# A change to a kernel

A Trainium2 kernel in raw Bass. Each change is traced through the code before it is run; then its result is given, and at the end why.

## The inputs

From the reference program:

~~~python
D_MODEL = 1024
BATCH = 1
SEQ = 512
DEPTH = 2
DEC_BATCH = 8
DEC_SEQ = 1
PAST_LEN = 256
PAGE_SIZE = 128
N_MIXERS = 2
N_RET_LAYERS = (DEPTH + N_MIXERS - 1) // N_MIXERS
N_DSA_LAYERS = DEPTH // N_MIXERS
ALPHA = (2.0 * DEPTH) ** 0.25
BETA = (8.0 * DEPTH) ** -0.25
LN_EPS = 1e-5
RET_HEADS = 4
RET_DK = 256
RET_DV = 512
RET_QK = RET_HEADS * RET_DK
RET_V = RET_HEADS * RET_DV
RET_IN = 2 * RET_QK + 2 * RET_V
RET_CHUNK = 128
RET_ANGLE_BASE = 10000.0
GN_EPS = 1e-6
DSA_HEADS = 8
DSA_KV_HEADS = 2
DSA_HEAD_DIM = 128
DSA_GROUP = DSA_HEADS // DSA_KV_HEADS
DSA_Q = DSA_HEADS * DSA_HEAD_DIM
DSA_KV = DSA_KV_HEADS * DSA_HEAD_DIM
IDX_HEADS = 16
IDX_DIM = 64
DSA_TOPK = 256
Q_BLOCK = 128
ROPE_THETA = 500000.0
ROT_DIM = DSA_HEAD_DIM // 4
IDX_ROT_DIM = IDX_DIM // 4
DSA_SPLITS = [DSA_Q, DSA_Q + DSA_KV, DSA_Q + 2 * DSA_KV,
              DSA_Q + 2 * DSA_KV + IDX_HEADS * IDX_DIM,
              DSA_Q + 2 * DSA_KV + IDX_HEADS * IDX_DIM + IDX_DIM]
N_GROUPS = 4
~~~

The reference program's inputs, by name, type and shape:

~~~text
x_prompt: float32 [1, 512, 1024]
x_sample: float32 [8, 1, 1024]
state_ret: float32 [1, 8, 4, 256, 512]
cache_k: float32 [1, 20, 128, 2, 128]
cache_v: float32 [1, 20, 128, 2, 128]
cache_kidx: float32 [1, 20, 128, 64]
page_table: int32 [8, 2]
c_prompt: float32 [1, 1024]
c_sample: float32 [8, 1024]
w_mod: float32 [2, 1024, 6144]
b_mod: float32 [2, 6144]
ln1_g: float32 [2, 1024]
ln1_b: float32 [2, 1024]
ln2_g: float32 [2, 1024]
ln2_b: float32 [2, 1024]
w_in_ret: float32 [1, 1024, 6144]
gn_ret_g: float32 [1, 2048]
w_out_ret: float32 [1, 2048, 1024]
w_in_dsa: float32 [1, 1024, 2640]
w_out_dsa: float32 [1, 1024, 1024]
w_router: float32 [1024, 16]
b_router: float32 [16]
w_gate: float32 [2, 16, 1024, 512]
w_up: float32 [2, 16, 1024, 512]
w_down: float32 [2, 16, 512, 1024]
~~~

## The kernel

This version passes the check below. Parts that the changes do not touch are left out, as marked.

~~~python
import math
from contextlib import ExitStack
import numpy as np
import concourse.bass as bass
from concourse import mybir
F32 = mybir.dt.float32
BF16 = mybir.dt.bfloat16
I32 = mybir.dt.int32
F32R = mybir.dt.float32r
ALU = mybir.AluOpType
ACT = mybir.ActivationFunctionType
AX = mybir.AxisListType
P = 128
D = 1024
KD = D // P
SEQ, DEC = 512, 8
NT = SEQ // P
TOK = SEQ + DEC
TILES = NT + 1
# ... lines 20 to 22 left out
NB = 512
RH, RDK, RDV = 4, 256, 512
# ... lines 25 to 38 left out
NE, NG, EPG = 16, 4, 4
FE = 512
MAXB = -(-TOK // P)
ITEMS = 24
# ... lines 43 to 54 left out
def constants():
# ... lines 56 to 106 left out
    tok = np.zeros((P, TILES), np.int32)
# ... lines 108 to 113 left out
def trunk(nc, A, O):
    ctx = ExitStack()
    with ctx:
        sems = {}
        def S(name):
            if name not in sems:
                sems[name] = ctx.enter_context(nc.semaphore(name))
            return sems[name]
        def sb(name, shape, dt=F32):
            return ctx.enter_context(nc.sbuf_tensor(name, shape, dt))
        def dram(name, shape, dt=F32):
            return nc.dram_tensor(name, shape, dt, kind="Internal").ap()
# ... lines 126 to 133 stand in the diff
        RING = sb("RING", [P, 3, KD * NB])
        MWORDS = 21504
        M_AT = nc.sbuf_base
# ... lines 137 to 140 left out
        rotc = sb("rotc", [P, 2, TILES, P])
        tok = sb("tok", [P, TILES], I32)
        zero_i = sb("zero_i", [P, ITEMS], I32)
# ... lines 144 to 150 left out
        gates = sb("gates", [P, 2, TILES])
# ... lines 152 to 158 stand in the diff
        ptab = sb("ptab", [1, DEC * NPG], I32)
        def C(name, r=P):
            o, w = _cols[name]
            return cst[0:r, o:o + w]
        def view(off, *shape, r=P, region=None):
            n = int(np.prod(shape))
            assert off + n <= MWORDS
            v = M[0:r, off:off + n]
            if len(shape) == 1:
                return v
            names = "abcd"[:len(shape)]
            return v.rearrange(f"p ({' '.join(names)}) -> p {' '.join(names)}",
                               **{k: s for k, s in zip(names[1:], shape[1:])})
# ... lines 172 to 197 left out
        for i, (key, _) in enumerate(stream):
            brought[i % 3] += 16 * N_LOADS.get(key[0], 1)
            place[key] = (i, i % 3, brought[i % 3])
        def slot(key, k=KD, n=NB):
            return RING[:, place[key][1], 0:k * n].rearrange("p (k n) -> p k n", n=n)
        def wait_slot(eng, key):
            eng.wait_ge(S(f"ring_full{place[key][1]}"), place[key][2])
# ... lines 205 to 211 stand in the diff
        CSIL = view(D, D, r=DEC + 1)
        BMOD = view(2 * D, 6 * D, r=DEC + 1)
        MODV = view(8 * D, 6 * D, r=DEC + 1)
# ... lines 215 to 225 left out
        V = view(o, TILES, 2 * NB)
        o += TILES * 2 * NB
        RT, T1, RO = view(o, NB), view(o + NB, NB), view(o + 2 * NB, NB)
# ... lines 229 to 234 stand in the diff
        gnmv = sb("gnmv", [P, 2, TILES, 2])
        gnsd = sb("gnsd", [P, 2, TILES])
        gnrs = sb("gnrs", [P, 2, TILES])
        EPT = {0: RT, 2: view(0, NB)}
# ... lines 239 to 277 left out
        KIBT = [view(o, LS), view(o + LS, LS)]
        o += 2 * LS
        assert o <= MWORDS, o
        o = 0
# ... lines 282 to 287 stand in the diff
        PTS = sb("PTS", [P, KVH, NPG, DEC * GRP])
        PNW = sb("PNW", [DEC, KVH, DEC * GRP])
        DG = sb("DG", [DEC * GRP, KVH, DEC * GRP])
        def over(name, shape, dt, base, words):
            return nc.alloc_sbuf_tensor_at(name, shape, dt, offset=base + 4 * words)
        WH = over("WH", [P, SPLIT, 4, NB], F32R, M_AT, 0)
        WL = over("WL", [P, SPLIT, 4, NB], F32R, M_AT, SPLIT * UW)
# ... lines 295 to 301 stand in the diff
        AE = view(o, FE)
        o += FE
        ATH = over("ATH", [P, 2, FE // P, P], F32R, M_AT, o)
# ... lines 305 to 311 stand in the diff
        ro = [2 * SPLIT * UW + 2 * D]
        def rview(*shape):
            ro[0] += int(np.prod(shape))
            assert ro[0] <= MWORDS
            return view(ro[0] - int(np.prod(shape)), *shape)
        LG, PR, KEY, EQ, S1, S2, PM, DST = [rview(TILES, NE) for _ in range(8)]
# ... lines 318 to 345 stand in the diff
            def kpn(w, at, n):
                return w.rearrange("(k p) n -> p k n", p=P)[:, :, at:at + n]
            def wait_free(i):
                if i >= 3:
                    for name, v in stream[i - 3][1]:
                        sp.wait_ge(S(name), v)
            def load(key):
                i, s, _ = place[key]
# ... lines 354 to 356 left out
                if kind == "state":
                    _, hp, b2 = key
# ... lines 359 to 367 left out
                elif kind in ("v", "g"):
                    at = {"v": 2 * RH * RDK, "g": 2 * RH * RDK + RH * RDV}[kind]
# ... lines 370 to 378 left out
                sp.dma_start(dst, src).then_inc(S(f"ring_full{s}"), 16)
            def load_pages(key):
                i, s, _ = place[(key,)]
# ... lines 382 to 395 left out
            def load_unit(l, e, unit, s):
                _, w, h = unit
                src = A[w][l, e].rearrange("o (k p) n -> p (o k) n", p=P)
                src = src[:, :, h * NB:(h + 1) * NB] if w == "w_down" else src[:, 4 * h:4 * h + 4, :]
                sp.dma_start(raw(s), src).then_inc(S(f"raw_in{s}"), 16)
            def moe_loads(l):
# ... lines 402 to 427 stand in the diff
                        load_pages(key[0])
                    else:
                        load(key)
            sp.dma_start(ptab[0:1, :], A["page_table"].rearrange("(o b) j -> o (b j)", o=1)).then_inc(S("ptab_in"), 16)
            sp.wait_ge(S("ptab_in"), 16)
# ... lines 433 to 436 left out
            for name, v in out_waits:
                sp.wait_ge(S(name), v)
        @block.tensor
        def _(pe):
            def transposes(dst, srcs, sem):
                for d_, s_ in zip(dst, srcs):
                    r = s_.shape[0]
                    last = pe.transpose(d_, s_, ident[0:r, 0:r])
                last.then_inc(S(sem), 1)
# ... lines 446 to 494 left out
            item = 0
# ... lines 496 to 597 left out
            pe.wait_ge(S("ret_ev"), item)
            out_product(0, YT, 2)
            def experts(l):
# ... lines 601 to 609 left out
                for t in range(TILES + 1):
                    for t2 in range(min(t, TILES - 1) + 1):
                        last = pe.matmul(bank[1][:, t * NE:(t + 1) * NE], bf_cum[:, 0 if t2 == t else 1, :], mb[:, t2, :],
                                         start=t2 == 0, stop=t2 == min(t, TILES - 1))
                last.then_inc(S(f"rank_mm{l}"), 1)
                if l == 0:
# ... lines 616 to 670 stand in the diff
            def turn_d():
# ... lines 672 to 805 left out
        def _(act):
            def vectors(m, n, parts, sample):
                l, half = divmod(m, 2)
                for i, p_ in parts:
                    at = (3 * half + p_) * D
                    act.dma_start(BC[:, i, :], mod_d[l, DEC:DEC + 1, at:at + D].to_broadcast([P, D])).then_inc(S(n), 16)
                    act.dma_start(SC[:, i, :], mod_d[l, 0:DEC, at:at + D]).then_inc(S(n), 16)
            def modulated(m):
# ... lines 814 to 819 left out
                for t in range(TILES):
                    R = rows(t)
                    for g in range(2):
                        act.wait_ge(S("ht_ps"), 2 * TILES * m + 2 * t + g + 1)
                        act.activation(HT[:, 4 * g:4 * g + 4, cols(t)],
                                       bank[6 + g][:, 0:4 * R].rearrange("p (q r) -> p q r", r=R),
                                       ACT.Copy).then_inc(S("ht_ev"), 1)
            def closing(m):
                l, half = divmod(m, 2)
                vectors(m, "ep_in", ((0, 2),), True)
                for i, w in ((1, ("ln1_g", "ln2_g")[half]), (2, ("ln1_b", "ln2_b")[half])):
                    act.dma_start(BC[:, i, :], A[w][l:l + 1, :].to_broadcast([P, D])).then_inc(S("ep_in"), 16)
            def roots(m):
                act.wait_ge(S("ln_var"), 1 * m + 1)
                act.activation(lnsd[:, :], lnmv[:, :, 1], ACT.Sqrt, bias=C("lneps"), scale=1.0).then_inc(S("ln_sd"), 1)
            act.dma_start(CROW[0:DEC, :], A["c_sample"]).then_inc(S("c_in"), 16)
            act.dma_start(CROW[DEC:DEC + 1, :], A["c_prompt"]).then_inc(S("c_in"), 16)
            act.dma_start(cst[:, :], A["cst"]).then_inc(S("cst_in"), 16)
            act.dma_start(BMOD[:, :], A["b_mod"][0:1, :].to_broadcast([DEC + 1, 6 * D]))\
                .then_inc(S("bmod_in"), 16)
            act.dma_start(rotc[:, :, :, :], A["rotc"]).then_inc(S("const_in"), 16)
            act.dma_start(tok[:, :], A["tok"]).then_inc(S("const_in"), 16)
            act.dma_start(wr[:, :, :], A["w_router"].rearrange("(k p) e -> p k e", p=P)).then_inc(S("const_in"), 16)
# ... lines 843 to 849 stand in the diff
            act.activation(CSIL[:, :], CROW[:, :], ACT.Silu).then_inc(S("c_silu"), 1)
            act.wait_ge(S("mod_ev"), 12)
            act.dma_start(mod_d[0], MODV[:, :]).then_inc(S("mod_st0"), 16)
            def mod1(part):
                for n in part:
                    act.wait_ge(S("mod_mm"), 12 + n + 1)
                    if n:
                        act.wait_ge(S("mod_st1"), 16 * n)
                    act.activation(MS1, bank[2 + n % 4][0:DEC + 1, :], ACT.Copy).then_inc(S("mod_ev"), 1)
            modulated(0)
            item = qk = yt = 0
            for hp in range(2):
# ... lines 862 to 865 left out
                act.dma_start(GNB, A["gn_ret_g"][0:1, hp * D:(hp + 1) * D].to_broadcast([P, D])).then_inc(S("gn_in"), 16)
                def take_qk():
# ... lines 868 to 872 left out
                    act.activation(dst[:, :, cols(t)], bank[2 + qk % 2][:, 0:4 * R].rearrange("p (q r) -> p q r", r=R),
                                   ACT.Copy).then_inc(S("qk_ev"), 1)
                    qk += 1
                for i in range(2 * TILES):
                    t = i % TILES
                    R = rows(t)
                    act.wait_ge(S("ret_mm"), item + 1)
# ... lines 880 to 927 left out
                for i in range(2 * TILES):
                    t = i % TILES
                    act.wait_ge(S("ret_mm"), item + 1)
# ... lines 931 to 933 left out
                    act.activation(SG[i % 2][0:rows(t), :], bank[item % 2][0:rows(t), :], ACT.Silu).then_inc(S("ret_ev"), 1)
# ... lines 935 to 942 left out
            def experts(l):
# ... lines 944 to 949 left out
                act.wait_ge(S(f"lg_sub{l}"), 1)
# ... lines 951 to 972 stand in the diff
                        used(u)
                        act.wait_ge(S("at_ps1" if j == 0 else "at_ps0"), i + 1 + j)
# ... lines 975 to 1004 stand in the diff
            def take_d(i):
# ... lines 1006 to 1009 left out
                if n == 5:
                    act.activation(KIT[:, cols(t)], bank[2 + i % 2][:, 0:R], ACT.Copy).then_inc(S("d_tev"), 1)
                else:
                    nq = dst.shape[1]
                    act.activation(dst[:, :, cols(t)], bank[2 + i % 2][:, 0:nq * R].rearrange("p (q r) -> p q r", r=R),
                                   ACT.Copy).then_inc(S("d_tev"), 1)
            for i in range(6 * TILES):
# ... lines 1017 to 1023 left out
                act.activation(dst, bank[i % 2][0:R, 0:w], ACT.Copy).then_inc(S("d_ev"), 1)
# ... lines 1025 to 1060 left out
            for b in range(DEC):
# ... lines 1062 to 1064 left out
                act.activation(KIBT[b % 2][:, 0:PAST], bank[0][:, 0:PAST], ACT.Copy).then_inc(S("ki_ev"), 1)
                for n in range(KVH):
                    act.wait_ge(S("kk_t"), 2 * b + n + 1)
                    act.activation(KBT[:, b, n, 0:PAST], bank[1 + n][:, 0:PAST], ACT.Copy).then_inc(S("kk_ev"), 1)
# ... lines 1069 to 1079 left out
            for n in range(KVH):
# ... lines 1081 to 1083 left out
                act.activation(PNW[:, n, :], bank[4 + n][0:DEC, 0:r], ACT.Copy).then_inc(S("s_ptev"), 1)
# ... lines 1085 to 1095 left out
                dst = O["y_prompt"][0, t * P:(t + 1) * P, :] if t < NT else O["y_sample"].rearrange("b t d -> (b t) d")
                act.dma_start(dst, X[0:rows(t), t, :]).then_inc(S("y_out"), 16)
# ... lines 1098 to 1110 stand in the diff
                for hh in range(2):
                    h = 2 * hp + hh
# ... lines 1113 to 1121 left out
            def mod1(part):
                for n in part:
# ... lines 1124 to 1132 left out
                    pool.dma_start(mod_d[1][:, n * NB:(n + 1) * NB], MS1).then_inc(S("mod_st1"), 16)
            def experts(l):
# ... lines 1135 to 1138 left out
                for t in range(TILES):
                    pool.wait_ge(S("hn"), TILES * m + t + 1)
                    pool.dma_start(h_d[cols(t), :], HN[t % 2][0:rows(t), :]).then_inc(S(f"h_st{t % 2}"), 16)
# ... lines 1142 to 1145 left out
                for k in range(2):
                    for t in range(TILES):
                        R = rows(t)
                        pool.indirect_dma_start(out=slot_d, out_offset=bass.IndirectOffsetOnAxis(ap=dest_i[0:R, k, t:t + 1], axis=0),
# ... lines 1150 to 1170 stand in the diff
                for t in range(TILES):
# ... lines 1172 to 1174 left out
                    for k in range(2):
                        pool.indirect_dma_start(out=YG[t % 2][k][0:R, :], out_offset=None, in_=y_d,
                                                in_offset=bass.IndirectOffsetOnAxis(ap=dest_c[0:R, k, t:t + 1], axis=0))\
                            .then_inc(S(f"yg_in{t % 2}"), 16)
            experts(0)
            for t in range(TILES):
                R = rows(t)
                pool.wait_ge(S("d_rot"), 2 * TILES + t + 1)
                for src, name in ((KV[0:R, t, 0:KVH * HD], "k"), (KV[0:R, t, KVH * HD:], "v")):
# ... lines 1184 to 1192 left out
        def _(dve):
            TS, TT, STT = dve.tensor_scalar, dve.tensor_tensor, dve.scalar_tensor_tensor
            def modulated(m):
                dve.wait_ge(S("bc_in"), 64 * m + 64)
                for t in range(TILES):
# ... lines 1198 to 1205 left out
                    TT(HN[t % 2][0:R, :], HN[t % 2][0:R, :], sh, ALU.add).then_inc(S("hn"), 1)
            def norm(m):
# ... lines 1208 to 1225 left out
                for t in range(TILES):
                    TT(X[0:rows(t), t, :], X[0:rows(t), t, :], BC[0:rows(t), 2, :], ALU.add).then_inc(S("x_rdy"), 1)
# ... lines 1228 to 1242 left out
            for j in range(2):
                for name in ("a_rdy", "y_ev_d", "at_lo"):
                    dve.engine_nop().then_inc(S(f"{name}{j}"), 1)
            dve.engine_nop().then_inc(S("lo_rdy"), UNIT0)
            dve.memset(gnmv[:, :, :, :], 1.0)
            dve.memset(lnmv[:, :, :], 1.0)
            dve.memset(gates[:, :, :], 0.0)
            dve.memset(qmask[:, :, :, :], 0.0)
            dve.memset(QM[:, :, :, :], 0.0)
            dve.memset(WM[:, :, :, :], 0.0)
            dve.wait_ge(S("cst_in"), 16)
            dve.tensor_copy(bf_cum[:, 0, :], C("cum"))
            dve.tensor_copy(bf_cum[:, 1, :], C("ones"))
            dve.drain()
# ... lines 1257 to 1259 left out
            for n in range(12):
                dve.wait_ge(S("mod_mm"), n + 1)
                one = 1.0 if n in (2, 3, 8, 9) else 0.0
                STT(MODV[:, n * NB:(n + 1) * NB], bank[n % 2][0:DEC + 1, :], one, BMOD[:, n * NB:(n + 1) * NB],
                    ALU.add, ALU.add).then_inc(S("mod_ev"), 1)
# ... lines 1265 to 1268 left out
            for hp in range(2):
# ... lines 1270 to 1339 left out
                dve.engine_nop().then_inc(S("gn_var"), 1)
# ... lines 1341 to 1353 left out
                    TT(vv, vv, SG[i % 2][0:R, :], ALU.mult).then_inc(S("y_rdy"), 1)
# ... lines 1355 to 1360 stand in the diff
                pl = bank[0][:, 0:TILES * NE].rearrange("p (t e) -> p t e", e=NE)
                b4 = br[:, :].rearrange("p (o e) -> p o e", o=1)
                TT(LG[:, 0:NT, :], pl[:, 0:NT, :], b4.to_broadcast([P, NT, NE]), ALU.add)
                TT(LG[0:DEC, NT, :], pl[0:DEC, NT, :], br[0:DEC, :], ALU.add)
# ... lines 1365 to 1368 left out
                TT(LG, LG, sp3(r1), ALU.subtract).then_inc(S(f"lg_sub{l}"), 1)
# ... lines 1370 to 1431 left out
                TT(mb[:, :, :], EQ, va, ALU.mult).then_inc(S(f"marks{l}"), 1)
# ... lines 1433 to 1442 left out
                TS(nbk, nbk, -1.0, 0.0, ALU.add, ALU.max)
                D_()
                dve.tensor_tensor_scan(cum, C("ones")[:, 0:NE], nbk, 0.0, ALU.mult, ALU.add)
                D_()
# ... lines 1447 to 1462 stand in the diff
                    D_()
                    dve.tensor_reduce(r1, EQ, AX.X, ALU.add)
                    D_()
                    dve.tensor_copy(dest_i[:, k, :], r1)
# ... lines 1467 to 1477 left out
                PW = (ITEMS - NE) // 2
                b2 = big.rearrange("p i e -> p (i e)")[:, 0:PW]
                TT(b2, C("pair")[:, 0:PW], cum[:, NE - 1:NE].to_broadcast([P, PW]), ALU.is_lt)
# ... lines 1481 to 1487 stand in the diff
                dve.engine_nop().then_inc(S(f"tables{l}"), 1)
            def experts(l):
                m = 2 * l + 1
# ... lines 1491 to 1510 stand in the diff
                        dve.wait_ge(S(f"sg{j}"), i + 1)
                        used(u)
# ... lines 1513 to 1539 stand in the diff
                    y1, y2 = (YG[t % 2][k][0:R, :] for k in range(2))
# ... lines 1541 to 1548 left out
                    STT(X[0:R, t, :], X[0:R, t, :], ALPHA, y1, ALU.mult, ALU.add).then_inc(S(f"cmb{l}"), 1)
# ... lines 1550 to 1580 left out
            for t in range(NT):
# ... lines 1582 to 1603 left out
                def normed(h):
# ... lines 1605 to 1608 left out
                    TS(E[a % 2][:, 0:L], E[a % 2][:, 0:L], ersum[:, a % 2:a % 2 + 1], None, ALU.mult).then_inc(S("p_rdy"), 1)
                for s in range(QH + 1):
                    if s < QH:
# ... lines 1612 to 1619 left out
                        TS(nbias[:, a % 2:a % 2 + 1], mx[:, a % 2:a % 2 + 1], -(HD ** -0.5), None, ALU.mult)\
                            .then_inc(S("nb_rdy"), 1)
                    if s:
                        normed(s - 1)
            dve.wait_ge(S("ot_ev"), NT * QH)
            dve.wait_ge(S("w_t"), 1)
            for b in range(DEC):
                dve.tensor_copy(WM[:, :, b, b], bank[0][0:DEC, 0:2 * DEC].rearrange("p (c b) -> p c b", c=2)[:, :, b])
                for n in range(KVH):
                    dve.tensor_copy(QM[:, b, n, b * GRP:(b + 1) * GRP], DQT[:, n * GRP:(n + 1) * GRP, SEQ + b])
            dve.drain()
            dve.engine_nop().then_inc(S("wm_rdy"), 1)
# ... lines 1632 to 1645 left out
            TS(BIS, SCS, -2.0e38, NEG, ALU.is_gt, ALU.mult).then_inc(S("s_bias"), 1)
            r = DEC * GRP
            for n in range(KVH):
# ... lines 1649 to 1653 left out
                TS(nbias[0:r, n:n + 1], mx[0:r, n:n + 1], -(HD ** -0.5), None, ALU.mult).then_inc(S("s_nb"), 1)
            for n in range(KVH):
# ... lines 1656 to 1660 left out
                TS(DG[:, n, :], ident[0:r, 0:r], PS[n][:, PAST:LS], None, ALU.mult).then_inc(S("s_p"), 1)
# ... lines 1662 to 1667 left out
def kernel(**inputs):
# ... lines 1669 to 1671 left out
    cst, rotc, tok = constants()
# ... lines 1673 to 1681 left out
~~~

## The check

Each version is built for the chip and then run in the instruction-level simulator with its race detector on. The run must end, and the outputs must be finite and agree with the reference within bounds. A version can fail by a data race, a semaphore race, a deadlock, NaN or inf, wrong values, a read of memory that it has not written, or a refusal by the build. The simulator fills memory that was never written with NaN and refuses most reads of bytes that still belong to an earlier tile.

## Change 1, to the kernel above

~~~diff
--- before.py
+++ after.py
@@ -126,8 +126,9 @@
         bank = [ctx.enter_context(nc.psum_tensor(f"bank{i}", [P, NB], F32)) for i in range(8)]
         mod_d = dram("mod_d", (DEPTH, DEC + 1, 6 * D))
         h_d = dram("h_d", (TOK, D))
-        slot_d = dram("slot_d", (ITEMS * P, 1), I32)
-        y_d = dram("y_d", (ITEMS * P, D))
+        slot_d = dram("slot_d", (P * ITEMS, 1), I32)
+        y_d = dram("y_d", (P * ITEMS, D))
+        y_items = y_d.rearrange("(p i) d -> p i d", i=ITEMS)
         X = sb("X", [P, TILES, D])
         HT_AT = nc.sbuf_base
         HT = sb("HT", [P, KD, TOK])
@@ -152,7 +153,7 @@
         dest_i = sb("dest_i", [P, 2, TILES], I32)
         eid_i = sb("eid_i", [P, ITEMS + 2], I32)
         np_i = sb("np_i", [P, DEPTH], I32)
-        slot_i = sb("slot_i", [P, 2], I32)
+        slot_i = sb("slot_i", [P, ITEMS], I32)
         slot_c = sb("slot_c", [P, 2], I32)
         dest_c = sb("dest_c", [P, 2, TILES], I32)
         primer = sb("primer", [P, 2], I32)
@@ -205,7 +206,7 @@
         tiles_of = [(TILES + 1) // 2, TILES // 2]
         UNITS = [(j, w, h) for j, w in ((0, "w_gate"), (0, "w_up"), (1, "w_gate"), (1, "w_up"), (0, "w_down"),
                                         (1, "w_down")) for h in range(2)]
-        RAW, SPLIT, AHEAD = 6, 4, 4
+        RAW, SPLIT = 6, 4
         UW = 4 * NB
         UNIT0 = 8
         CROW = view(0, D, r=DEC + 1)
@@ -229,6 +230,7 @@
         SG = [RT, T1]
         GNB = BC[:, 0, :]
         STATE = BC[:, 1:3, :].rearrange("p h (j v) -> p h j v", j=2)
+        ATT_AT = -(-nc.sbuf_base // 32) * 32
         att = sb("att", [P, 2, P])
         qmask = sb("qmask", [P, DEC, 4, DEC])
         gnst = sb("gnst", [P, TILES, 6])
@@ -282,6 +284,7 @@
         RLS = [view(0, 2, LS, r=DEC), view(2 * LS, 2, LS, r=DEC)]
         SCS, BIS = view(4 * LS, LS, r=DEC), view(5 * LS, LS, r=DEC)
         assert 6 * LS <= 3 * NB + 256
+        QM_AT = -(-nc.sbuf_base // 32) * 32
         QM = sb("QM", [P, DEC, KVH, DEC * GRP])
         WM = sb("WM", [DEC, 2, DEC, DEC])
         PS = [sb(f"PS{n}", [DEC * GRP, LS]) for n in range(KVH)]
@@ -295,7 +298,7 @@
         HGH = over("HGH", [P, 2, KD, P], F32R, HT_AT, 0)
         HGL = over("HGL", [P, 2, KD, P], F32R, HT_AT, 2 * D)
         o = 2 * SPLIT * UW
-        HG = view(o, D)
+        HG = [view(o, D), rotc[:, :, :, :].rearrange("p a t d -> p (a t d)")[:, 0:D]]
         o += D
         SGE = view(o, FE)
         o += FE
@@ -305,7 +308,7 @@
         o += 2 * FE
         ATL = over("ATL", [P, 2, FE // P, P], F32R, M_AT, o)
         o += 2 * FE
-        Y = view(o, D)
+        Y = [view(o, D), over("Y1", [P, D], F32, QM_AT, 0)]
         o += D
         assert o <= MWORDS, o
         HN = [view(2 * SPLIT * UW, D), view(2 * SPLIT * UW + D, D)]
@@ -318,28 +321,24 @@
         PAIRS = rview(TILES * NG, 6)
         GS, GK, GQ = [rview(TILES, NG) for _ in range(3)]
         r1, r2, r3, r4 = [rview(TILES) for _ in range(4)]
-        cntv, nbk, cum, sta, thr = [rview(NE) for _ in range(5)]
+        cntv, nbk, cum, sta = [rview(NE) for _ in range(4)]
         big = rview(ITEMS - NE + 2, NE)
         itf = rview(ITEMS - NE + 2)
-        mb = sb("mb", [P, TILES, NE], BF16)
+        mb = over("mb", [P, TILES, NE], BF16, ATT_AT, 0)
         YG = [[view((2 * b + k) * D, D) for k in range(2)] for b in range(2)]
         EPM = view(4 * D, D)
         out_waits = [("rp_st", 16 * RH), *[(f"state_st{s}", 32 * state_uses[s]) for s in range(3)], ("kv_st", 16 * 3 * TILES), ("y_out", 16 * TILES)]
-        def pairs(eng, l):
-            first = 0
-            for k in range(l):
-                first = first + eng.value_load(np_i[0:1, k:k + 1], min_val=1, max_val=ITEMS // 2)
-            return first, eng.value_load(np_i[0:1, l:l + 1], min_val=1, max_val=ITEMS // 2)
-        def raw(s):
-            return RING[:, :, :].rearrange("p a w -> p (a w)")[:, s * UW:(s + 1) * UW].rearrange("p (k n) -> p k n", n=NB)
-        def raw_count(l, first, k, u):
-            s = u % RAW
-            return ((first + k) * 2 + ((1 if s < AHEAD else 0) * l + u // RAW + 1)) * 16
         def pairs_before(eng, l):
             first = 0
             for k in range(l):
-                first = first + eng.value_load(np_i[0:1, k:k + 1], min_val=1, max_val=ITEMS // 2)
+                first = first + (eng.value_load(np_i[0:1, k:k + 1], min_val=NE // 2 - 1, max_val=ITEMS // 2 - 1) + 1)
             return first
+        def pairs(eng, l):
+            return pairs_before(eng, l), eng.value_load(np_i[0:1, l:l + 1], min_val=NE // 2 - 1, max_val=ITEMS // 2 - 1)
+        def raw(s):
+            return RING[:, :, :].rearrange("p a w -> p (a w)")[:, s * UW:(s + 1) * UW].rearrange("p (k n) -> p k n", n=NB)
+        def raw_count(i, u):
+            return (i * (len(UNITS) // RAW) + u // RAW + 1) * 16
         block = ctx.enter_context(nc.Block())
         @block.sync
         def _(sp):
@@ -402,26 +401,25 @@
                 last = N_FIRST if l == 0 else len(stream)
                 for i in range(last, last + 3):
                     wait_free(i)
-                for u in range(AHEAD):
+                for u in range(RAW):
                     load_unit(l, slice(UNITS[u][0], UNITS[u][0] + 1), UNITS[u], u)
                 sp.wait_ge(S(f"tables{l}"), 1)
-                sp.wait_ge(S(f"scattered{l}"), 16 * 2 * TILES)
-                first, count = pairs(sp, l)
-                with sp.Fori(0, count) as k:
-                    i = first + k
-                    for j in range(2):
-                        sp.wait_ge(S(f"slots_used{j}"), i + 1)
-                        sp.dma_start(slot_i[:, j:j + 1], slot_d[bass.ds((k * 2 + j) * P, P), :])\
-                            .then_inc(S(f"slots_in{j}"), 16)
-                    for u in range(AHEAD, AHEAD + len(UNITS)):
+                first, last = pairs(sp, l)
+                def pair(k, upto):
+                    item = None
+                    for u in range(RAW, upto):
                         unit = UNITS[u % len(UNITS)]
-                        if u in (AHEAD, 6, 8, 10, len(UNITS), len(UNITS) + 2) or unit[2] == 0:
-                            at = k * 2 + unit[0] + 2 * (u // len(UNITS))
+                        if item != (unit[0], u // len(UNITS)):
+                            item = (unit[0], u // len(UNITS))
+                            at = k * 2 + item[0] + 2 * item[1]
                             e = sp.value_load(eid_i[0:1, bass.ds(at, 1)], min_val=0, max_val=NE - 1)
-                        sp.wait_ge(S("lo_rdy"), i * len(UNITS) + (AHEAD * l + UNIT0 + u - RAW + 1))
+                        sp.wait_ge(S("lo_rdy"), (first + k) * len(UNITS) + (UNIT0 + u - RAW + 1))
                         load_unit(l, bass.ds(e, 1), unit, u % RAW)
+                with sp.Fori(0, last) as k:
+                    pair(k, RAW + len(UNITS))
+                pair(last, len(UNITS))
                 if l == 0:
-                    sp.wait_ge(S("lo_rdy"), (first + count) * len(UNITS) + AHEAD + UNIT0)
+                    sp.wait_ge(S("lo_rdy"), (first + last) * len(UNITS) + (len(UNITS) + UNIT0))
             def loads(part):
                 for key, _ in part:
                     if key[0].endswith("pg"):
@@ -616,55 +614,56 @@
                     mod1(range(8, 12))
                     pe.wait_ge(S("mod_ev"), 24)
                 pe.wait_ge(S(f"tables{l}"), 1)
-                first, count = pairs(pe, l)
-                with pe.Fori(0, count) as k:
-                    i = first + k
-                    def split_mm(out, xh, xl, u, sem_name, start, stop):
-                        pe.wait_ge(S("lo_rdy"), i * len(UNITS) + (AHEAD * l + UNIT0 + u + 1))
+                first, last = pairs(pe, l)
+                def turn_rows(j, i):
+                    pe.wait_ge(S(f"rows_in{j}"), (i + 1) * 16)
+                    pe.wait_ge(S(f"at_lo{j}"), i + 1)
+                    for g in range(2):
+                        transposes([bank[2 * j + g][:, q * P:(q + 1) * P] for q in range(4)],
+                                   [HG[j][:, (4 * g + q) * P:(4 * g + q + 1) * P] for q in range(4)], f"hg_ps{j}")
+                def pair(i, end):
+                    def split_mm(out, xh, xl, u, start, stop):
+                        pe.wait_ge(S("lo_rdy"), i * len(UNITS) + (UNIT0 + u + 1))
                         for c in range(4):
                             for n, (x_, w_) in enumerate(((xh, WH), (xh, WL), (xl, WH))):
-                                last = pe.matmul(out, x_[:, c, :], w_[:, u % SPLIT, c, :], start=start and c == n == 0,
+                                done = pe.matmul(out, x_[:, c, :], w_[:, u % SPLIT, c, :], start=start and c == n == 0,
                                                  stop=stop and c == 3 and n == 2)
-                        last.then_inc(S(sem_name), 1)
-                    def turn_rows(j):
-                        pe.wait_ge(S(f"rows_in{j}"), (i + 1) * 16)
-                        if j == 0:
-                            pe.wait_ge(S("at_lo0"), i + 1)
-                            pe.wait_ge(S("y_ev_d0"), i + 1)
-                        else:
-                            pe.wait_ge(S("y_ev_a0"), i + 1)
-                            pe.wait_ge(S("at_lo1"), i + 1)
-                        for g in range(2):
-                            transposes([bank[2 * j + g][:, q * P:(q + 1) * P] for q in range(4)],
-                                       [HG[:, (4 * g + q) * P:(4 * g + q + 1) * P] for q in range(4)], f"hg_ps{j}")
+                        done.then_inc(S("unit_used"), 1)
                     def up(j, c, u):
                         for h in range(2):
                             split_mm(bank[4 + 2 * j + c][:, :], HGH[:, j, 4 * h:4 * h + 4, :], HGL[:, j, 4 * h:4 * h + 4, :],
-                                     u + h, "unit_used", h == 0, h == 1)
+                                     u + h, h == 0, h == 1)
                     def turn_a(j):
                         pe.wait_ge(S(f"a_rdy{j}"), i + 2)
-                        transposes([bank[3 * j][:, q * P:(q + 1) * P] for q in range(4)],
+                        transposes([bank[2 * j][:, q * P:(q + 1) * P] for q in range(4)],
                                    [AE[:, q * P:(q + 1) * P] for q in range(4)], f"at_ps{j}")
-                    def down(j, u):
-                        pe.wait_ge(S(f"at_lo{j}"), i + 2)
-                        for h in range(2):
-                            split_mm(bank[(1, 4)[j] + h][:, :], ATH[:, j, :, :], ATL[:, j, :, :], u + h, "unit_used",
-                                     True, True)
-                    turn_rows(0)
+                    def down(j, h, u):
+                        split_mm(bank[4 + 2 * j + h][:, :], ATH[:, j, :, :], ATL[:, j, :, :], u, True, True)
                     pe.wait_ge(S("hg_lo0"), 2 * (i + 1))
+                    pe.wait_ge(S("y_ev_d0"), i + 1)
+                    up(0, 0, 0)
+                    turn_rows(1, i)
+                    pe.wait_ge(S("y_ev_a0"), i + 1)
+                    up(0, 1, 2)
+                    pe.wait_ge(S("hg_lo1"), 2 * (i + 1))
                     pe.wait_ge(S("y_ev_d1"), i + 1)
-                    up(0, 0, 0)
-                    pe.wait_ge(S("y_ev_a1"), i + 1)
-                    up(0, 1, 2)
-                    turn_rows(1)
-                    pe.wait_ge(S("hg_lo1"), 2 * (i + 1))
-                    pe.wait_ge(S("a_rdy1"), i + 1)
                     up(1, 0, 4)
                     turn_a(0)
+                    pe.wait_ge(S("y_ev_a1"), i + 1)
                     up(1, 1, 6)
-                    down(0, 8)
+                    pe.wait_ge(S("at_lo0"), i + 2)
+                    down(0, 0, 8)
                     turn_a(1)
-                    down(1, 10)
+                    down(0, 1, 9)
+                    if not end:
+                        turn_rows(0, i + 1)
+                    pe.wait_ge(S("at_lo1"), i + 2)
+                    down(1, 0, 10)
+                    down(1, 1, 11)
+                turn_rows(0, first)
+                with pe.Fori(0, last) as k:
+                    pair(first + k, False)
+                pair(first + last, True)
             experts(0)
             modulated(2)
             dt = 0
@@ -843,7 +842,6 @@
             act.dma_start(br[:, :], A["b_router"].rearrange("(o e) -> o e", o=1).to_broadcast([P, NE])).then_inc(S("const_in"), 16)
             act.dma_start(X[:, 0:NT, :], A["x_prompt"][0].rearrange("(t p) d -> p t d", p=P)).then_inc(S("x_in"), 16)
             act.dma_start(X[0:DEC, NT, :], A["x_sample"].rearrange("b t d -> (b t) d")).then_inc(S("x_in"), 16)
-            act.dma_start(primer[:, :], A["tok"][:, 0:2]).then_inc(S("y_st"), 16)
             act.wait_ge(S("c_in"), 32)
             for j in range(2):
                 act.nop().then_inc(S(f"y_ev_a{j}"), 1)
@@ -951,22 +949,21 @@
                 act.activation(PR, LG, ACT.Exp).then_inc(S(f"lg_exp{l}"), 1)
                 if l == 0:
                     mod1(range(6, 12))
-                def high(i, k, first, u):
-                    act.wait_ge(S(f"raw_in{u % RAW}"), raw_count(l, first, k, u))
+                def high(i, u):
+                    act.wait_ge(S(f"raw_in{u % RAW}"), raw_count(i, u))
                     act.wait_ge(S("unit_used"), i * len(UNITS) + (UNIT0 + u - SPLIT + 1))
                     act.activation(WH[:, u % SPLIT, :, :], raw(u % RAW), ACT.Copy).then_inc(S("hi_rdy"), 1)
                 first = pairs_before(act, l)
-                for u in range(AHEAD):
-                    high(first, 0, first, u)
+                for u in range(SPLIT):
+                    high(first, u)
                 act.wait_ge(S(f"tables{l}"), 1)
-                first, count = pairs(act, l)
-                with act.Fori(0, count) as k:
-                    i = first + k
-                    def take_rows(j):
-                        for g in range(2):
-                            act.wait_ge(S(f"hg_ps{j}"), 2 * i + g + 3)
-                            act.activation(HGH[:, j, 4 * g:4 * g + 4, :], bank[2 * j + g][:, :].rearrange("p (q r) -> p q r", r=P),
-                                           ACT.Copy).then_inc(S(f"hg_hi{j}"), 1)
+                first, last = pairs(act, l)
+                def take_rows(j, i):
+                    for g in range(2):
+                        act.wait_ge(S(f"hg_ps{j}"), 2 * i + (g + 3))
+                        act.activation(HGH[:, j, 4 * g:4 * g + 4, :], bank[2 * j + g][:, :].rearrange("p (q r) -> p q r", r=P),
+                                       ACT.Copy).then_inc(S(f"hg_hi{j}"), 1)
+                def pair(i, end):
                     def used(u):
                         act.wait_ge(S("unit_used"), i * len(UNITS) + (UNIT0 + u + 1))
                     def gate(j, u):
@@ -975,30 +972,33 @@
                         act.activation(SGE, bank[4 + 2 * j][:, :], ACT.Silu).then_inc(S(f"sg{j}"), 1)
                     def take_a(j):
                         act.wait_ge(S(f"at_ps{j}"), i + 2)
-                        act.activation(ATH[:, j, :, :], bank[3 * j][:, :].rearrange("p (q r) -> p q r", r=P), ACT.Copy)\
+                        act.activation(ATH[:, j, :, :], bank[2 * j][:, :].rearrange("p (q r) -> p q r", r=P), ACT.Copy)\
                             .then_inc(S(f"at_hi{j}"), 1)
                     def take_y(j, u):
                         used(u)
-                        act.wait_ge(S("y_st"), (i * 2 + j + 1) * 16)
-                        act.activation(Y[:, NB:D], bank[(1, 4)[j] + 1][:, :], ACT.Copy).then_inc(S(f"y_ev_a{j}"), 1)
-                        act.wait_ge(S(f"y_ev_d{j}"), i + 2)
-                        act.wait_ge(S(f"y_ev_a{j}"), i + 2)
-                        act.dma_start(y_d[bass.ds((k * 2 + j) * P, P), :], Y).then_inc(S("y_st"), 16)
-                    take_rows(0)
-                    for u in range(AHEAD, AHEAD + len(UNITS)):
-                        high(i, k, first, u)
+                        act.wait_ge(S(f"y_st{j}"), (i + 1) * 16)
+                        act.activation(Y[j][:, NB:D], bank[5 + 2 * j][:, :], ACT.Copy).then_inc(S(f"y_ev_a{j}"), 1)
+                    for u in range(SPLIT, SPLIT + len(UNITS)):
+                        if not end or u < len(UNITS):
+                            high(i, u)
                         if u == 5:
+                            take_rows(1, i)
                             gate(0, 1)
-                        if u == 7:
-                            take_rows(1)
                         if u == 9:
                             gate(1, 5)
                             take_a(0)
+                        if u == 12:
+                            take_a(1)
                         if u == 13:
-                            take_a(1)
+                            if not end:
+                                take_rows(0, i + 1)
                             take_y(0, 9)
                         if u == 15:
                             take_y(1, 11)
+                take_rows(0, first)
+                with act.Fori(0, last) as k:
+                    pair(first + k, False)
+                pair(first + last, True)
                 roots(m)
             experts(0)
             modulated(2)
@@ -1098,13 +1098,13 @@
         @block.gpsimd
         def _(pool):
             for j in range(2):
-                pool.engine_nop().then_inc(S(f"slots_used{j}"), 1)
+                pool.dma_start(primer[j:j + 1, :], A["tok"][j:j + 1, 0:2]).then_inc(S(f"y_st{j}"), 16)
             nc.gpsimd.memset(zero_i[:, :], 0).then_inc(S("zeros"), 1)
             pool.wait_ge(S("c_t"), 1)
             zero_f = HT[:, 0:2, :].rearrange("p k t -> p (k t)")[:, 0:D]
             nc.gpsimd.memset(zero_f, 0.0).then_inc(S("zeros"), 1)
             pool.wait_ge(S("zeros"), 2)
-            pool.dma_start(y_d[NE * P:, :].rearrange("(i p) d -> p i d", p=P),
+            pool.dma_start(y_items[:, NE:, :],
                            zero_f.rearrange("p (o d) -> p o d", o=1).to_broadcast([P, ITEMS - NE, D])).then_inc(S("y_zero"), 16)
             pool.dma_start(slot_d.rearrange("(p i) o -> p (i o)", p=P), zero_i[:, :]).then_inc(S("slot_zero"), 16)
             for hp in range(2):
@@ -1150,21 +1150,36 @@
                                                 in_=tok[0:R, t:t + 1], in_offset=None).then_inc(S(f"scattered{l}"), 16)
                 if l == 0:
                     mod1(range(8, 12))
+                pool.wait_ge(S(f"scattered{l}"), 16 * 2 * TILES)
+                pool.dma_start(slot_i[:, :], slot_d.rearrange("(p i) o -> p (i o)", i=ITEMS)).then_inc(S("slots_in"), 16)
                 for par in range(2):
                     pool.wait_ge(S(f"h_st{par}"), 16 * (l + 1) * tiles_of[par])
-                first, count = pairs(pool, l)
-                with pool.Fori(0, count) as k:
-                    i = first + k
-                    for j in range(2):
-                        pool.wait_ge(S(f"slots_in{j}"), (i + 1) * 16)
-                        pool.wait_ge(S(f"hg_ps{1 - j}"), 2 * i + 2 + 2 * j)
-                        nc.gpsimd.tensor_tensor(slot_c[:, j:j + 1], slot_i[:, j:j + 1], zero_i[:, 0:1], ALU.add)\
-                            .then_inc(S(f"slots_used{j}"), 1)
-                        pool.drain()
-                        pool.indirect_dma_start(out=HG, out_offset=None, in_=h_d,
-                                                in_offset=bass.IndirectOffsetOnAxis(ap=slot_c[:, j:j + 1], axis=0))\
-                            .then_inc(S(f"rows_in{j}"), 16)
-                pool.wait_ge(S("y_st"), ((first + count) * 2 + 1) * 16)
+                pool.wait_ge(S("mod_st1"), 16 * 12)
+                pool.wait_ge(S("slots_in"), 16 * (l + 1))
+                first, last = pairs(pool, l)
+                def gather(j, k):
+                    pool.wait_ge(S(f"hg_ps{j}"), (first + k) * 2 + 2)
+                    nc.gpsimd.tensor_tensor(slot_c[:, j:j + 1], slot_i[:, bass.ds(k * 2 + j, 1)], zero_i[:, 0:1], ALU.add)
+                    pool.drain()
+                    pool.indirect_dma_start(out=HG[j], out_offset=None, in_=h_d,
+                                            in_offset=bass.IndirectOffsetOnAxis(ap=slot_c[:, j:j + 1], axis=0))\
+                        .then_inc(S(f"rows_in{j}"), 16)
+                def store(j, k):
+                    pool.wait_ge(S(f"y_ev_d{j}"), (first + k) + 2)
+                    pool.wait_ge(S(f"y_ev_a{j}"), (first + k) + 2)
+                    pool.dma_start(y_items[:, bass.ds(k * 2 + j, 1), :].rearrange("p o d -> p (o d)"), Y[j][:, :])\
+                        .then_inc(S(f"y_st{j}"), 16)
+                gather(0, 0)
+                gather(1, 0)
+                with pool.Fori(0, last) as k:
+                    gather(0, k + 1)
+                    gather(1, k + 1)
+                    store(0, k)
+                    store(1, k)
+                store(0, last)
+                store(1, last)
+                for j in range(2):
+                    pool.wait_ge(S(f"y_st{j}"), ((first + last) + 2) * 16)
                 nc.gpsimd.tensor_tensor(dest_c[:, :, :], dest_i[:, :, :],
                                         zero_i[:, 0:2 * TILES].rearrange("p (k t) -> p k t", k=2), ALU.add)
                 pool.drain()
@@ -1355,6 +1370,7 @@
             mixer_close(0)
             def route(l):
                 D_ = dve.drain
+                flat = lambda v: v.rearrange("p t e -> p (t e)")
                 dve.memset(LG, 0.0)
                 D_()
                 dve.wait_ge(S(f"lg_mm{l}"), TILES)
@@ -1447,16 +1463,18 @@
                 TT(sta, cum, nbk, ALU.subtract)
                 D_()
                 STT(sta, sta, float(NE - 1), C("e"), ALU.add, ALU.subtract)
-                D_()
                 rr = rk[:, 0:TILES, :]
-                TS(DST, rr, float(P), float(P), ALU.is_ge, ALU.mult)
-                D_()
-                TT(DST, DST, sta.rearrange("p (o e) -> p o e", o=1).to_broadcast([P, TILES, NE]), ALU.mult)
-                TS(thr, C("e"), float(P), None, ALU.mult)
-                D_()
-                TT(DST, DST, thr.rearrange("p (o e) -> p o e", o=1).to_broadcast([P, TILES, NE]), ALU.add)
-                D_()
-                TT(DST, DST, rr, ALU.add)
+                TS(KEY, rr, float(P), None, ALU.is_ge)
+                D_()
+                TT(EQ, KEY, sta.rearrange("p (o e) -> p o e", o=1).to_broadcast([P, TILES, NE]), ALU.mult)
+                for b_ in range(2, MAXB):
+                    STT(flat(KEY), bank[1][:, 0:TILES * NE], float(b_ * P), flat(KEY), ALU.is_ge, ALU.add)
+                    D_()
+                STT(flat(DST), bank[1][:, 0:TILES * NE], float(ITEMS), flat(EQ), ALU.mult, ALU.add)
+                D_()
+                STT(flat(DST), flat(KEY), float(1 - P * ITEMS), flat(DST), ALU.mult, ALU.add)
+                D_()
+                TT(DST, DST, C("e").rearrange("p (o e) -> p o e", o=1).to_broadcast([P, TILES, NE]), ALU.add)
                 D_()
                 for k, Sk in enumerate((S1, S2)):
                     TT(EQ, DST, Sk, ALU.mult)
@@ -1481,7 +1499,7 @@
                 D_()
                 dve.tensor_reduce(r1[:, 0:1], b2, AX.X, ALU.add)
                 D_()
-                TS(r1[:, 0:1], r1[:, 0:1], float(NE // 2), None, ALU.add)
+                TS(r1[:, 0:1], r1[:, 0:1], float(NE // 2 - 1), None, ALU.add)
                 D_()
                 dve.tensor_copy(np_i[:, l:l + 1], r1[:, 0:1])
                 D_()
@@ -1491,20 +1509,19 @@
                 modulated(m)
                 route(l)
                 def low(i, u):
-                    dve.wait_ge(S("hi_rdy"), i * len(UNITS) + (AHEAD * l + u + 1))
+                    dve.wait_ge(S("hi_rdy"), i * len(UNITS) + (u + 1))
                     TT(WL[:, u % SPLIT, :, :], raw(u % RAW), WH[:, u % SPLIT, :, :].bitcast(F32), ALU.subtract)\
                         .then_inc(S("lo_rdy"), 1)
                 first = pairs_before(dve, l)
-                for u in range(AHEAD):
+                for u in range(SPLIT):
                     low(first, u)
-                first, count = pairs(dve, l)
-                with dve.Fori(0, count) as k:
-                    i = first + k
-                    def take_rows(j):
-                        for g in range(2):
-                            dve.wait_ge(S(f"hg_hi{j}"), 2 * i + g + 1)
-                            TT(HGL[:, j, 4 * g:4 * g + 4, :], bank[2 * j + g][:, :].rearrange("p (q r) -> p q r", r=P),
-                               HGH[:, j, 4 * g:4 * g + 4, :].bitcast(F32), ALU.subtract).then_inc(S(f"hg_lo{j}"), 1)
+                first, last = pairs(dve, l)
+                def take_rows(j, i):
+                    for g in range(2):
+                        dve.wait_ge(S(f"hg_hi{j}"), 2 * i + (g + 1))
+                        TT(HGL[:, j, 4 * g:4 * g + 4, :], bank[2 * j + g][:, :].rearrange("p (q r) -> p q r", r=P),
+                           HGH[:, j, 4 * g:4 * g + 4, :].bitcast(F32), ALU.subtract).then_inc(S(f"hg_lo{j}"), 1)
+                def pair(i, end):
                     def used(u):
                         dve.wait_ge(S("unit_used"), i * len(UNITS) + (UNIT0 + u + 1))
                     def act_times_up(j, u):
@@ -1513,27 +1530,35 @@
                         TT(AE, SGE, bank[5 + 2 * j][:, :], ALU.mult).then_inc(S(f"a_rdy{j}"), 1)
                     def take_a(j):
                         dve.wait_ge(S(f"at_hi{j}"), i + 1)
-                        TT(ATL[:, j, :, :], bank[3 * j][:, :].rearrange("p (q r) -> p q r", r=P),
+                        TT(ATL[:, j, :, :], bank[2 * j][:, :].rearrange("p (q r) -> p q r", r=P),
                            ATH[:, j, :, :].bitcast(F32), ALU.subtract).then_inc(S(f"at_lo{j}"), 1)
                     def take_y(j, u):
                         used(u)
-                        dve.wait_ge(S("y_st"), (i * 2 + j + 1) * 16)
-                        dve.tensor_copy(Y[:, 0:NB], bank[(1, 4)[j]][:, :]).then_inc(S(f"y_ev_d{j}"), 1)
-                    take_rows(0)
-                    for u in range(AHEAD, AHEAD + len(UNITS)):
-                        low(i, u)
+                        dve.wait_ge(S(f"y_st{j}"), (i + 1) * 16)
+                        dve.tensor_copy(Y[j][:, 0:NB], bank[4 + 2 * j][:, :]).then_inc(S(f"y_ev_d{j}"), 1)
+                    for u in range(SPLIT, SPLIT + len(UNITS)):
                         if u == 7:
-                            take_rows(1)
                             act_times_up(0, 3)
+                        if u == 11:
+                            act_times_up(1, 7)
+                        if not end or u < len(UNITS):
+                            low(i, u)
+                        if u == 5:
+                            take_rows(1, i)
                         if u == 9:
                             take_a(0)
-                        if u == 11:
-                            act_times_up(1, 7)
+                        if u == 12:
+                            take_a(1)
                         if u == 13:
-                            take_a(1)
+                            if not end:
+                                take_rows(0, i + 1)
                             take_y(0, 9)
                         if u == 15:
                             take_y(1, 11)
+                take_rows(0, first)
+                with dve.Fori(0, last) as k:
+                    pair(first + k, False)
+                pair(first + last, True)
                 dve.wait_ge(S("ep_in"), 64 * m + 64)
                 for t in range(TILES):
                     R = rows(t)
~~~

### Trace

1. Hunks in order.
- DRAM: `slot_d`, `y_d` become partition-major, with a new view `y_items`.
- `slot_i` grows to [P, ITEMS].
- `AHEAD` goes; six raw units are preloaded.
- `ATT_AT` and `QM_AT` record addresses. `mb` is laid over `att`, `HG[1]` over `rotc`, `Y[1]` over `QM_AT`.
- `thr` goes; `np_i` now holds pairs minus one; `pairs` and `raw_count` are rewritten.
- SP, PE, ACT, DVE: the pair body is peeled for the last pair. Banks become 2j, 2j+1 for rows, 2j for A, 4+2j+h for the down product.
- Pool: primers on `y_st0/1`, one slot load, gathers a pair ahead, stores moved from ACT.
- Route: `DST` = p*ITEMS + item; the count loses 1.

2. Slot arithmetic. With rank r, b = floor(r/128), KEY counts thresholds 128 to 512 (MAXB = 5), so KEY = b. DST = 24r + [b≥1]·sta + b(1−3072) + e = 24(r−128b) + e + b + [b≥1]·sta. The old item was e + [b≥1]·sta + b, so this is the same item in the new layout. The removed drain after `sta` is covered: `TS(KEY, ...)` does not read `sta`, and a `D_()` follows before `TT(EQ, KEY, sta...)`. The first threshold STT reads KEY after that same drain, and later ones each follow a drain. Each STT has at most one PSUM input.

3. Counts. `last` is 7 to 11, `pairs_before` adds `+ 1`. Lows per layer: 4 + 12·last + 8 = 12·(last+1), so `i * len(UNITS)` holds in layer 1 without the old AHEAD term. SP: u=6 waits lo_rdy ≥ 12i+9, which is unit 0 lowered with the initial 8. `raw_count(0, 13)` = (0+2+1)·16 = 48, the third load of slot 1. `pair(last, len(UNITS))` brings units 6 to 11 only. The six preloads match experts 0 and 1 (u=4,5 are j=1 gate).

4. Does the PE/ACT/DVE order deadlock? Pair 0: PE runs up(0,0) on lows 0,1. ACT u=5 then meets `take_rows(1, i)`, whose transposes PE issues right after. DVE does act_times_up(0,3) before low(7); it needs unit 3, which PE reaches without low 7. PE `turn_a(0)` then gets a_rdy0; up(1,1) needs low 7, behind only that. DVE at u=11 waits unit 7 and sg1; ACT gave sg1 at u=9. PE `turn_a(1)` follows down(0,0,8), whose low 8 and at_lo0 are earlier. At u=12, high(12) needs unit 8, done. `turn_rows(0, i + 1)` needs rows_in0, gathered by Pool when hg_ps0 reaches 2(i)+4, the current pair's transposes. The last pair skips it. Every wait is met.

5. Are banks reused too early? Bank 0: turn_a(0) follows `hg_lo0`; turn_rows(0,i+1) waits `at_lo0` ≥ i+2, after take_a. Bank 2: turn_a(1) follows `hg_lo1`, and the next turn_rows(1) waits `at_lo1`. Banks 4 to 7: down waits at_lo, which follows both gate and up reads; the next up waits y_ev_d0, y_ev_a0, y_ev_d1, y_ev_a1 for banks 4, 5, 6, 7 respectively. AE: act_times_up(1,7) waits unit 7, and PE matmuls complete in program order, so turn_a(0) has read it. SGE is closed by the `at_ps` wait.

6. Stores. Primer gives y_st{j}=16; take_y at i=0 waits 16, i=1 waits 32, the first store. The end waits (first+last+2)·16: last+1 stores plus primer plus earlier pairs. The indirect gather's `slot_c` column is rewritten only after hg_ps{j}, which follows rows_in{j}, the full DMA completion. The slot load waits all scatters.

7. Overlay `mb` on `att`: 160 bytes inside 1024; printed lines place `att` among the retention buffers. `HG[1]` takes 1024 of rotc's 1280 words. Whether anything in layer 1 reads `rotc` again stands in lines left out; its last axis of 128 fits half of RET_DK=256, a layer-0 table. This stays open.

8. Overlay `Y[1]` on `QM_AT`: 1024 words. QM is 8·2·32 = 512 words, WM 2·8·8 = 128 on top of it, then 384 words of PS. Who reads QM and WM, and do they need earlier contents? At the start of the DVE program: `dve.memset(QM[:, :, :, :], 0.0)` and `dve.memset(WM[:, :, :, :], 0.0)`. Both come before the first mixer. Then `experts(0)` runs take_y(1,11): `dve.tensor_copy(Y[j][:, 0:NB], ...)` with j=1 writes 512 words, exactly all of QM; ACT writes `Y[j][:, NB:D]`, covering WM and PS.

9. After experts(0) comes the sparse-attention mixer. DVE fills `QM[:, b, n, b * GRP:(b + 1) * GRP]` and `WM[:, :, b, b]` only: for b=0, n=0, 4 of 32 columns; the other 28 hold what was there. Before the change that was zero. Now it is the last layer-0 pair's j=1 expert output, first 512 features. No printed line clears QM or WM again between; the diff adds no memset. Since QM's shape gives each b all DEC·GRP columns with one block filled, it is a block-masked operand: stray columns put products of other samples' keys into the rows of a sample's scores. The matmuls themselves are left out, but the initial zeroing shows the mask is needed. WM, the index-weight mask, is spoiled on partitions 0 to 7 likewise, disturbing the top-k scores.

10. Kind of failure. The bytes were written and are finite (projected activations), and the old memset precedes the overlay through the pipeline's semaphores, so neither NaN nor an unwritten read follows. Later DVE writes to QM come after Pool's `y_st` waits and the `yg_in` chain, so no race either.

11. Weighing. The schedule, banks, counts and slot layout close. The open rotc question would also give wrong values. The QM/WM zeros lost in layer 0 are certain on every schedule from the printed lines. The forecast is that the run ends with finite but wrong sample outputs; the remaining doubt is an unseen clearing line.

Verdict before the run: it gives wrong values (chance of passing: 10 in 100).

### Result

The version read memory that it had not written, or went out of bounds.

~~~text
RuntimeError: Attempt to read data for sbuf tensor WM (id: 45) accessed memory that's potentially conflicting with
  - Y1_55 (line 295, 
~~~

## Trying a fix

Steps 8 and 9 found this fault. WM (id 45) is the tensor read. Y1_55 owns the conflicting bytes, and line 295 is its allocation, the return in `over`. `Y[1]` overwrites the early zeros of QM and WM; both need clearing after `experts(0)`.

~~~diff
--- before.py
+++ after.py
@@ -1264,6 +1264,4 @@
             dve.memset(gates[:, :, :], 0.0)
             dve.memset(qmask[:, :, :, :], 0.0)
-            dve.memset(QM[:, :, :, :], 0.0)
-            dve.memset(WM[:, :, :, :], 0.0)
             dve.wait_ge(S("cst_in"), 16)
             dve.tensor_copy(bf_cum[:, 0, :], C("cum"))
@@ -1649,4 +1647,7 @@
             dve.wait_ge(S("ot_ev"), NT * QH)
             dve.wait_ge(S("w_t"), 1)
+            dve.memset(QM[:, :, :, :], 0.0)
+            dve.memset(WM[:, :, :, :], 0.0)
+            dve.drain()
             for b in range(DEC):
                 dve.tensor_copy(WM[:, :, b, b], bank[0][0:DEC, 0:2 * DEC].rearrange("p (c b) -> p c b", c=2)[:, :, b])
~~~

The two memsets now rewrite every QM and WM byte after layer 0's stores, and the drain orders them before the diagonal copies; `wm_rdy` still follows. No count or space changes. Ordering against Pool's last read of Y1 likely rests on the left-out `yg_in` wait. PS also lies under Y1, so an incomplete write there, or a fault in layer 1, could still show. These weigh little against a direct cure. Chance of passing: 86 in 100.

The patched version passed the check.

The run bears out that the bytes of `QM` and `WM` left to `Y[1]` were the only fault this check met. The message names `WM` alone, and both masks were cleared in one patch, so the fault in `QM` follows from the printed code and was not shown separately. The patched version was not run on a chip. The patch cures it: `Y[1]` stays where it is and nothing of the change is given up. That layer 0's stores precede the memsets rests on left-out lines, as the forecast says. Clearing right after DVE's layer-0 combine is another possible place, which was not tried and rests on the same left-out waits. Dropping the early memsets was not tested alone.

## Why change 1 failed

The deciding rule is the check's: most reads of bytes that still belong to another tile are refused, finite or not, and this read of `WM` is one of them. DVE's later block copies give back only the blocks `WM[:, :, b, b]` and `QM[:, b, n, b * GRP:(b + 1) * GRP]`. Before the change a separate `Y = view(o, D)` inside `M` protected the masks.

A chip would be harmed too (not run): the off-block elements would hold expert outputs instead of zeros.

The trace in hindsight. The cause was reached in steps 8 and 9, but step 10 gave it the wrong kind. It argued "The bytes were written and are finite" and concluded that "neither NaN nor an unwritten read follows". That tested only for unwritten memory. The check as printed also refuses bytes that belong to an earlier tile, and `Y1` is a tensor of its own made by `over`. Step 8's word count and step 9's block writes together give the refusal before any output can be compared. Step 11 rightly held the lost zeros certain on every schedule, but its forecast that the run ends with finite but wrong sample outputs, and the verdict with it, is false.

Step 7 left the `rotc` overlay open as a second possible fault. The patched version keeps that overlay and passes, so no run shows a fault there. The arithmetic of steps 2, 3 and 6 recounts correctly.

To carry over. When a buffer is laid over one that was zeroed once at the start and is later only partly rewritten, check who restores the remaining bytes after the overlay's last write. Under this checker, where the overlay is a tensor of its own, most reads of them under the old name are refused before any value is compared.
